# A change to a kernel

A Trainium2 kernel in Tile. Each change is traced through the code before it is run; then its result is given, and at the end why.

## The inputs

From the reference program:

~~~python
D_MODEL = 2048
BATCH = 1
SEQ = 256
DEPTH = 2
N_MEM = 256
N_MIXERS = 2
N_DIFF_LAYERS = (DEPTH + 1) // 2
N_MLA_LAYERS = DEPTH // 2
ROPE_THETA = 500000.0
Q_BLOCK = 128
EPS = 1e-6
DA_HEAD_DIM = 128
DA_HEADS = D_MODEL // (2 * DA_HEAD_DIM)
DA_ROT = DA_HEAD_DIM // 4
MLA_NOPE = 128
MLA_ROPE = 64
MLA_V = 128
MLA_HEADS = D_MODEL // MLA_V
MLA_Q_LORA = D_MODEL // 4
MLA_KV_LORA = D_MODEL // 4
CA_HEADS = 4
CA_HEAD_DIM = 128
D_FF = 4 * D_MODEL
kernel_name = "hybrid_diffattn_mla_memxattn_sqrelu"
_drawn_inputs = setup_inputs
def setup_inputs(seed: int = 0) -> dict:
    key = jax.random.key(seed)
    ks = jax.random.split(key, 22)
    D = D_MODEL
    return {
        "x": _normal(ks[0], (BATCH, SEQ, D), 1.0),
        "mem": _normal(ks[1], (BATCH, N_MEM, D), 1.0),
        "positions": jnp.broadcast_to(jnp.arange(SEQ, dtype=jnp.int32), (BATCH, SEQ)),
        "attn_norm": _gain(ks[2], (DEPTH, D)),
        "cross_norm": _gain(ks[3], (DEPTH, D)),
        "mlp_norm": _gain(ks[4], (DEPTH, D)),
        "mem_norm": _gain(ks[5], (D,)),
        "final_norm": _gain(ks[6], (D,)),
        "da_wqkv": _normal(ks[7], (N_DIFF_LAYERS, D, 3 * D), D ** -0.5),
        "da_lambda": _normal(ks[8], (N_DIFF_LAYERS, 4, DA_HEAD_DIM), 0.1),
        "da_subln": _gain(ks[9], (N_DIFF_LAYERS, 2 * DA_HEAD_DIM)),
        "da_wo": _normal(ks[10], (N_DIFF_LAYERS, D, D), D ** -0.5),
        "mla_wdown": _normal(ks[11], (N_MLA_LAYERS, D, MLA_Q_LORA + MLA_KV_LORA + MLA_ROPE), D ** -0.5),
        "mla_q_norm": _gain(ks[12], (N_MLA_LAYERS, MLA_Q_LORA)),
        "mla_kv_norm": _gain(ks[13], (N_MLA_LAYERS, MLA_KV_LORA)),
        "mla_wuq": _normal(ks[14], (N_MLA_LAYERS, MLA_Q_LORA, MLA_HEADS * (MLA_NOPE + MLA_ROPE)), MLA_Q_LORA ** -0.5),
        "mla_wukv": _normal(ks[15], (N_MLA_LAYERS, MLA_KV_LORA, MLA_HEADS * (MLA_NOPE + MLA_V)), MLA_KV_LORA ** -0.5),
        "mla_wo": _normal(ks[16], (N_MLA_LAYERS, MLA_HEADS * MLA_V, D), (MLA_HEADS * MLA_V) ** -0.5),
        "ca_wq": _normal(ks[17], (DEPTH, D, CA_HEADS * CA_HEAD_DIM), D ** -0.5),
        "ca_wkv": _normal(ks[18], (DEPTH, D, 2 * CA_HEADS * CA_HEAD_DIM), D ** -0.5),
        "ca_wo": _normal(ks[19], (DEPTH, CA_HEADS * CA_HEAD_DIM, D), (CA_HEADS * CA_HEAD_DIM) ** -0.5),
        "mlp_wup": _normal(ks[20], (DEPTH, D, D_FF), D ** -0.5),
        "mlp_wdown": _normal(ks[21], (DEPTH, D_FF, D), D_FF ** -0.5),
    }
def setup_inputs(seed=0):
    import zlib
    import numpy as np
    out = dict(_drawn_inputs(seed))
    spreads = {}
    factors = {'cross_norm': 8.0,
     'mlp_norm': 2.703,
     'mem_norm': 8.0,
     'final_norm': 2.789,
     'da_subln': 3.83,
     'mla_q_norm': 8.0,
     'mla_kv_norm': 8.0}
    for name, (base, spread) in spreads.items():
        noise = np.random.default_rng([zlib.crc32(name.encode()), seed]).standard_normal(out[name].shape)
        drawn = base * np.exp(spread * noise) if base else spread * noise
        out[name] = __import__('jax').numpy.asarray(drawn.astype(out[name].dtype))
    for name, factor in factors.items():
        out[name] = (out[name] * factor).astype(out[name].dtype)
    return out
~~~

## The kernel

This version passes the check below. Parts that the changes do not touch are left out, as marked.

~~~python
import math
from contextlib import ExitStack
import numpy as np
import concourse.bass as bass
import concourse.tile as tile
from concourse import mybir
from concourse._compat import with_exitstack
F32 = mybir.dt.float32
F32R = mybir.dt.float32r
I32 = mybir.dt.int32
AF = mybir.ActivationFunctionType
ALU = mybir.AluOpType
AX = mybir.AxisListType
P = 128
D = 2048
S = 256
NT = 2
# ... lines 18 to 25 stand in the diff
SC_DA = 1.0 / math.sqrt(128)
SC_MLA = 1.0 / math.sqrt(192)
SC_CA = 1.0 / math.sqrt(128)
DA_ROT, MLA_ROPE = 32, 64
NF = DA_ROT // 2 + MLA_ROPE // 2
G_ATTN, G_CROSS, G_MLP, G_MEM, G_Q, G_KV, G_SUB, NG = 0, 32, 64, 96, 112, 116, 120, 122
C_ID, C_MASK, C_FREQ, NC_ = 0, 128, 256, 256 + NF
@with_exitstack
def trunk(ctx, tc, x, xT, mem, memT, positions, gcols, gfinal, lam_vecs, consts, W, out):
    nc = tc.nc
    def pool(name, bufs, space=None):
        kw = {"space": space} if space else {}
        return ctx.enter_context(tc.tile_pool(name=name, bufs=bufs, **kw))
# ... lines 39 to 49 stand in the diff
        return f"{s}_{serial[0]}"
# ... lines 51 to 60 stand in the diff
    class Task:
        def __init__(self, gen):
            self.gen = gen
            self.done = False
            self.waits = None
            self.ready = clock[0]
            self.serial = serial[0]
            side.append(self)
            self.step()
        def step(self):
            try:
                d = next(self.gen)
            except StopIteration:
                self.done = True
                side.remove(self)
                return
            if isinstance(d, Task):
                self.waits = d
            else:
                self.waits = None
                self.ready = clock[0] + d
        def due(self):
            if self.waits is not None:
                if not self.waits.done:
                    return math.inf
                self.waits = None
                self.ready = clock[0]
            return self.ready
    def pump():
        while True:
            now = [t for t in side if t.due() <= clock[0]]
            if not now:
                return
            min(now, key=lambda t: (t.ready, t.serial)).step()
    def need(tasks):
        for task in tasks:
            while not task.done:
                nxt = min(side, key=lambda t: (t.due(), t.serial))
                clock[0] = max(clock[0], nxt.due())
                nxt.step()
    class Held:
        def __init__(self, tile):
            self.tile = tile
            self.tasks = []
# ... lines 105 to 110 stand in the diff
        while not free_banks[0]:
            yield 0.5
        free_banks[0] -= 1
        return bank()
    def give_back():
        free_banks[0] += 1
    def mmul(o, stationary, moving, start, stop):
        n = 1
        for d in moving.shape[1:]:
            n *= d
        clock[0] += max(0.11, n / 2400 + 0.0133)
        return nc.tensor.matmul(o, stationary, moving, start=start, stop=stop)
    def flip(o, src):
        clock[0] += 0.109
        nc.tensor.transpose(o, src, ident)
    def f32(ap):
        return ap.bitcast(F32)
    def load(dst, src, queue=None):
        tc.keep_in_program_order((queue or nc.sync).dma_start(dst, src))
    stream = []
    def raw_tile():
        return wraw.tile([P, 4 * CH], F32, tag="raw", name=nm("raw"))
    def split_weights(src, width, pieces=2, loads=1, queue=None):
        raw = raw_tile()
        n = 4 * width
# ... lines 136 to 141 stand in the diff
            at = i * m % (n // 2)
            if at == 0:
                halves.append([whalf.tile([P, 2 * CH], F32R, tag=tag, name=nm(tag)) for tag in ("whi", "wlo")])
            hi, lo = (w[:, at : at + m] for w in halves[-1])
            r = raw[:, i * m : (i + 1) * m]
            nc.scalar.copy(hi, r)
            nc.vector.tensor_tensor(lo, r, f32(hi), ALU.subtract)
# ... lines 149 to 159 stand in the diff
        fill()
        got = ready.pop(0)
        fill()
        taken[0] += 1
# ... lines 164 to 187 stand in the diff
            for h, (hi, lo) in enumerate(take()):
                ready_unit(u)
                for t in range(NT):
                    part(u, h, hi, lo, t)
        if turns:
            parts = [(u, h, *w) for u in (n - 2, n - 1) for h, w in enumerate(take())]
            for u in (n - 2, n - 1):
                ready_unit(u)
            for t in range(NT):
                for p in parts:
                    part(*p, t)
        return ps
    def mm3(o, sh, sl, mh, ml, start, stop):
# ... lines 201 to 213 stand in the diff
    def split(dst, t, src):
        n = src.shape[1]
        hi = dst[:, 0, :n, t * P : (t + 1) * P]
# ... lines 217 to 223 stand in the diff
        for k in range(4):
            flip(pt[:, k * P : (k + 1) * P], src[:, k * P : (k + 1) * P])
        return pt.rearrange("p (k t) -> p k t", k=4)
    def given_unit(src, u, gcol):
        dst = Held(unit())
        rows = raw_tile().rearrange("p (k t) -> p k t", t=S)
        for k in (0, 2):
            load(rows[:, k : k + 2], src[:, 4 * u + k : 4 * u + k + 2, :])
            for i in (k, k + 1):
                raw, hi, gain = rows[:, i], dst[:, 0, i], g[:, gcol + 4 * u + i : gcol + 4 * u + i + 1]
# ... lines 234 to 236 left out
    def sum_squares(acc, src):
        junk = work.tile([P, CH], mybir.dt.bfloat16, tag="junk", name=nm("junk"), bufs=1)
        nc.scalar.activation(junk[:, : src.shape[1]], src, AF.Square, accum_out=acc)
    def rsqrt_mean(ss, n, count, extra=None):
# ... lines 241 to 244 left out
    def row_norm(ss, count):
        tot = small.tile([P, 1], F32, tag="tot", name=nm("tot"))
        nc.vector.tensor_reduce(tot, ss, AX.X, ALU.add)
        return rsqrt_mean(tot, 1, count)
    def times(r, c, keep_name):
        o = small.tile([P, 1], F32, tag="times", name=nm(keep_name))
        nc.vector.tensor_scalar(o, r, c, None, ALU.mult)
        return o
    class Stream:
# ... lines 254 to 260 stand in the diff
            xc = xs[t][:, c * CH : (c + 1) * CH]
            def task():
                sum_squares(self.ss[t][:, c : c + 1], xc)
                yield T_ADD
                pt = transpose4(xc, ps)
                split(self.units[c], t, scaled(pt, g[:, self.gcol + 4 * c : self.gcol + 4 * c + 4]))
                yield T_TURN
            self.units[c].run(task())
# ... lines 269 to 279 stand in the diff
        a, b = view[:, :, 0:half], view[:, :, half : 2 * half]
        c = cos.unsqueeze(1).broadcast_to([P, heads, half])
        s = sin.unsqueeze(1).broadcast_to([P, heads, half])
        m = [work.tile([P, heads, half], F32, tag=f"rope{i}", name=nm("rope"), padded_shape=[P, 4, 32], bufs=1) for i in range(2)]
        n = [work.tile([P, heads, half], F32, tag=f"rope{i + 2}", name=nm("rope"), padded_shape=[P, 4, 32], bufs=1) for i in range(2)]
        e = nc.gpsimd
        e.tensor_tensor(m[0], a, c, ALU.mult)
        e.tensor_tensor(m[1], b, s, ALU.mult)
        e.tensor_tensor(n[0], b, c, ALU.mult)
        e.tensor_tensor(n[1], a, s, ALU.mult)
        e.tensor_tensor(a, m[0], m[1], ALU.subtract)
        e.tensor_tensor(b, n[0], n[1], ALU.add)
    def heads_T(ps, t, scale, dst, rot=None, spare=False, given=None):
        def task():
            while given and not given():
                yield 0.5
            e = evacuate(ps, scale() if given else scale)
            if rot:
                cos, sin, heads, half = rot
                rope(e.rearrange("p (h d) -> p h d", h=heads), cos, sin, heads, half)
            yield T_ROT if rot else T_EV
            b = ps
            if spare:
                b = yield from side_bank()
            split(dst, t, transpose4(e, b))
            if spare:
                give_back()
            yield T_TURN
        dst.run(task())
    def values(ps, t, scale, dst):
        hi = dst[:, 0, 2 * t : 2 * t + 2, :].rearrange("p a b -> p (a b)")
        lo = dst[:, 1, 2 * t : 2 * t + 2, :].rearrange("p a b -> p (a b)")
        nc.scalar.activation(hi, ps, AF.Copy, scale=scale)
        nc.vector.scalar_tensor_tensor(lo, ps, scale, f32(hi), ALU.mult, ALU.subtract)
    def val(v, half, kb, lo, n):
        return v[:, half, 2 * kb : 2 * kb + 2, :].rearrange("p a b -> p (a b)")[:, lo : lo + n]
    def softmax(sb, n):
# ... lines 317 to 323 stand in the diff
                pr[:, i * w : (i + 1) * w], sb[:, i * w : (i + 1) * w], AF.Exp,
                bias=nmax[:, i : i + 1], accum_out=ssum[:, i : i + 1],
            )
        rs = small.tile([P, 4], F32, tag="rsum", name=nm("rsum"))
        nc.vector.reciprocal(rs[:, :n], ssum[:, :n])
        return pr, rs
# ... lines 330 to 336 stand in the diff
    def scores(sb, blocks, nk, t, causal):
        m = len(blocks)
        view = sb[:, : m * nk].rearrange("p (m k) -> p m k", m=m)
        masked = causal and nk == P
        if masked:
            mmul(view, identr, maskr.unsqueeze(1).broadcast_to([P, m, P]), True, False)
        for b, pairs in enumerate(blocks):
            n = len(pairs)
            for i, (q, qi, mh, ml) in enumerate(pairs):
                qs = slice(t * P, (t + 1) * P)
                end = b == m - 1 if masked else not causal
                mm3(view[:, b], q[:, 0, qi, qs], q[:, 1, qi, qs], mh, ml, i == 0 and not masked, i == n - 1 and end)
# ... lines 349 to 355 stand in the diff
            pr, rs = softmax(sb, len(heads))
            nc.vector.tensor_tensor(
                pr.rearrange("p (h k) -> p h k", k=nk), pr.rearrange("p (h k) -> p h k", k=nk),
                rs[:, : len(heads)].unsqueeze(2).broadcast_to([P, len(heads), nk]), ALU.mult,
            )
            yield T_SM
            pt = transpose4(pr, sb)
            nb = nk // P
            for p in range(heads[0] // 2, heads[-1] // 2 + 1):
                at = (2 * p - heads[0]) * nb
                src = pt[:, at : at + 2 * nb].rearrange("p (h b) q -> p h b q", b=nb)
                hi = pTs[p][:, 0, :, :nb, t * P : (t + 1) * P]
# ... lines 368 to 380 left out
        def result(p, po):
            hi = dst[:, 0, 2 * p : 2 * p + 2, :]
            src = po.rearrange("p (h q) -> p h q", h=2)
# ... lines 384 to 386 left out
        def task():
            for i in inputs:
                yield i
            blocks = []
            if causal:
                blocks.append(Task(probs(0, range(4), P)))
                yield 2.7
            for p in range(2):
                for t in range(1 if causal else 0, NT):
                    blocks.append(Task(probs(t, range(2 * p, 2 * p + 2), S)))
                    yield 1.3
            for b in blocks:
                yield b
            if causal:
                for p in range(2):
                    po = yield from side_bank()
                    for i in range(2):
                        for kb in range(2):
                            weighted(po, p, i, kb, PASSES, kb == 0, kb == 1)
                    result(p, po)
                    give_back()
                    yield 1.3
            else:
                pos_ = []
                for p in range(2):
                    pos_.append((yield from side_bank()))
                while not v():
                    yield 0.5
                for kb, passes in ((0, PASSES), (1, PASSES[:2]), (1, PASSES[2:])):
                    for p in range(2):
                        for i in range(2):
                            weighted(pos_[p], p, i, kb, passes, kb == 0 and i == 0, passes == PASSES[2:] and i == 1)
                for p in range(2):
                    result(p, pos_[p])
                    give_back()
            yield T_TURN
        dst.run(task())
    def attend_diff(q, k, v, dst, coef, subcols):
        def block(t, heads, out):
# ... lines 426 to 430 left out
            pr, rs = softmax(sb, n)
            nc.vector.tensor_tensor(rs[:, :n], rs[:, :n], coef[:, :n], ALU.mult)
            a = work.tile([P, S], F32, tag="a", name=nm("a"))
            for i in range(len(heads)):
                p0 = pr[:, 2 * i * nk : (2 * i + 1) * nk]
                p1 = pr[:, (2 * i + 1) * nk : (2 * i + 2) * nk]
# ... lines 437 to 440 left out
            pT = prob_T(a, 2, sb)
# ... lines 442 to 447 left out
            for i, h in enumerate(heads):
                for kb in range(nb):
                    blk = slice((i * nb + kb) * P, (i * nb + kb + 1) * P)
                    mm3(
                        po[:, h * S : (h + 1) * S], pT[:, 0, blk], pT[:, 1, blk],
                        val(v, 0, kb, h * S, S), val(v, 1, kb, h * S, S), kb == 0, kb == nb - 1,
                    )
        def normed(t, blocks, out):
            for b in blocks:
                yield b
            po = out[0]
            ss = small.tile([P, 2], F32, tag="ss2", name=nm("ss2"))
# ... lines 460 to 466 stand in the diff
            )
            yield T_NORM
            split(dst, t, scaled(transpose4(os, po), subcols))
            give_back()
            yield T_TURN
        def task():
            for i in q.tasks + k.tasks:
                yield i
            out = [[], []]
            b0 = Task(block(0, (0, 1), out[0]))
            yield 4.0
            b1 = Task(block(1, (0,), out[1]))
            n0 = Task(normed(0, [b0], out[0]))
            yield 4.0
            b2 = Task(block(1, (1,), out[1]))
            yield Task(normed(1, [b1, b2], out[1]))
            yield n0
        dst.run(task())
    def plan_k(name, n, width=CH, start=0):
        plan.extend((name, start + i, width) for i in range(n))
    def plan_rows(name, g):
        plan.extend((name, 4 * c + g, CH) for c in range(4))
    plan_k("da_wqkv", 24)
    for gi in range(1, 4):
        plan_rows("da_wo", gi - 1)
        if gi < 3:
            plan_k("da_wqkv", 12, start=12 * (gi + 1))
    plan_k("ca_wkv0", 4)
    plan_rows("da_wo", 3)
    def plan_cross(l):
        plan_k(f"ca_wq{l}", 4)
# ... lines 498 to 506 stand in the diff
    plan_k("mla_wdown_end", 4, 320)
    def plan_mla(gi):
        plan.append(("mla_uq_rope", gi, 256))
        plan.append(("mla_uq", gi, CH))
        plan.append(("mla_ukv", 2 * gi, CH))
        plan.append(("mla_ukv", 2 * gi + 1, CH))
# ... lines 513 to 530 left out
    for _ in range(WARM):
        nc.tensor.matmul(idle, blank[:, :P], blank, start=True, stop=True)
    acts = []
# ... lines 534 to 542 left out
    ang, turn = (
        work.tile([P, 4, 32], F32, tag=f"rope{i}", name=n, bufs=1)
# ... lines 545 to 551 left out
    def x_pieces(at, n):
        for t, c in [(t, c) for t in range(NT) for c in range(4)][at : at + n]:
            xc = xs[t][:, c * CH : (c + 1) * CH]
# ... lines 555 to 560 left out
        norm.rstd = [row_norm(norm.ss[t], D)[:, 0:1] for t in range(NT)]
# ... lines 562 to 564 left out
    def tables():
# ... lines 566 to 577 left out
        nc.vector.scalar_tensor_tensor(ang, ang, math.pi / 2.0, turn, ALU.add, ALU.add)
        nc.vector.tensor_scalar(ang, ang, PI_LE, -PI_LE, ALU.min, ALU.max)
        nc.scalar.activation(cos, ang, AF.Sin)
        lv = lamv.rearrange("p (a b) d -> p a b d", b=2)
        nc.vector.tensor_tensor(lp, lv[:, :, 0, :], lv[:, :, 1, :], ALU.mult)
        nc.vector.tensor_reduce(ls, lp, AX.X, ALU.add)
        nc.scalar.activation(ls, ls, AF.Exp)
        nc.vector.memset(coef, 1.0)
        nc.vector.tensor_tensor(coef[:, 1:2], ls[:, 1:2], ls[:, 0:1], ALU.subtract)
        nc.vector.tensor_scalar(coef[:, 1:2], coef[:, 1:2], -LAMBDA_INIT, None, ALU.add)
# ... lines 588 to 601 stand in the diff
            k = keep.tile([P, 1], F32, name=nm("memr"))
            nc.vector.tensor_copy(k, r[:, 0:1])
            mem_rstd.append(k)
    def keep2(rs, scale, tag):
        o = []
        for t in range(NT):
            k = small.tile([P, 1], F32, tag=tag, name=nm(tag), bufs=4)
            nc.vector.tensor_scalar(k, rs[t], scale, None, ALU.mult)
            o.append(k)
        return o
    def mem_keys(m):
        mk = Held(unit())
        ps = matmul_chunk(m)
# ... lines 615 to 617 left out
    def mem_values(m):
        mv = unit()
        ps = matmul_chunk(m, turns=True)
        for t in range(NT):
# ... lines 622 to 628 stand in the diff
                add_residual(t, c, ps[t])
                nxt.feed(c, t, ps[t])
        return nxt
    def project_group(o, nxt=None, each=None):
        for c in range(4):
# ... lines 634 to 636 left out
            for t in range(NT):
                add_residual(t, c, ps[t])
                if nxt:
                    nxt.feed(c, t, ps[t])
    def attention(project, attend, mid, gcol):
        held = project(0)
        last = None
        m = []
        for gi in range(4):
# ... lines 646 to 652 left out
            last = o
        mk = mem_keys(m)
        nxt = Stream(gcol)
        project_group(last, nxt)
        return nxt, m, mk
    def cross(l, norm, m, mk):
# ... lines 659 to 661 left out
        ps = matmul_chunk(a)
        for t in range(NT):
            heads_T(ps[t], t, rq[t], q)
        o = Held(unit())
        mv = []
        attend4(
            lambda h, nk: [(q, h, mk[:, 0, h, :], mk[:, 1, h, :])], q.tasks + mk.tasks,
            lambda: mv[0] if mv else None, o, False,
        )
        mv.append(mem_values(m))
        return project_out([o], G_MLP + 16 * l)
    def mlp(l, norm, gnext):
# ... lines 674 to 709 stand in the diff
    hooks[2] = lambda: x_pieces(0, 1)
    hooks[3] = lambda: x_pieces(1, 1)
    hooks[4] = lambda: x_pieces(2, 2)
# ... lines 713 to 715 left out
    def project_diff(gi):
        q, k, v = Held(unit()), Held(unit()), unit()
        for i, dst in enumerate((q, k)):
            ps = matmul_chunk(acts)
# ... lines 720 to 724 left out
        ps = matmul_chunk(acts)
# ... lines 726 to 733 left out
    )
    norm = cross(0, norm, m, mk)
    norm = mlp(0, norm, G_ATTN + 16)
# ... lines 737 to 743 stand in the diff
            nc.scalar.activation(es[t][:, at : at + n], ps[t][:, lo : lo + n], AF.Copy, scale=rk[t])
    def latent(es, gcol):
        dst = Held(unit())
        rs = []
        def task(t):
            yield T_EV
            b = yield from side_bank()
            split(dst, t, scaled(transpose4(es[t], b), g[:, gcol : gcol + 4]))
            give_back()
            yield T_TURN
        for t in range(NT):
            ss = small.tile([P, 1], F32, tag="ssl", name=nm("ssl"))
            sum_squares(ss, es[t])
            rs.append(rsqrt_mean(ss, 1, CH)[:, 0:1])
# ... lines 758 to 764 stand in the diff
    ps = matmul_chunk(acts, LAT)
    latent_piece(eq, LAT, ps, 0, CH - LAT)
    latent_piece(ekv, 0, ps, CH - LAT, 2 * LAT - CH)
    cq, rs = latent(eq, G_Q)
    rq = keep2(rs, SC_MLA, "rq")
    ps = matmul_chunk(acts, 320)
# ... lines 771 to 777 stand in the diff
    ckv, rs = latent(ekv, G_KV)
    rkv = keep2(rs, 1.0, "rkv")
    def shared_key():
# ... lines 781 to 785 left out
        b = yield from side_bank()
        for t in range(NT):
            pt = b[:, 2 * t * P : 2 * (t + 1) * P]
# ... lines 789 to 794 left out
    def project_latent(gi):
        qr, q, k, v = Held(half_unit()), Held(unit()), Held(unit()), unit()
        ps = matmul_chunk([cq], 256)
        def rotated(ps):
# ... lines 799 to 805 left out
            for t in range(NT):
                pt = b[:, 2 * t * P : 2 * (t + 1) * P]
# ... lines 808 to 814 left out
        ps = matmul_chunk([cq])
# ... lines 816 to 819 left out
        ps = matmul_chunk([ckv])
        for t in range(NT):
            heads_T(ps[t], t, rkv[t], k, spare=True)
        ps = matmul_chunk([ckv])
# ... lines 824 to 826 left out
    def attend_latent(held, o):
        qr, q, k, v = held
        attend4(
            lambda h, nk: [
                (q, h, k[:, 0, h, :nk], k[:, 1, h, :nk]),
                (qr, h // 2, krope[:, 0, h % 2, :nk], krope[:, 1, h % 2, :nk]),
            ],
            qr.tasks + q.tasks + k.tasks + krope.tasks, v, o, True,
        )
    norm, m, mk = attention(project_latent, attend_latent, lambda gi: None, G_CROSS + 16)
    norm = cross(1, norm, m, mk)
# ... lines 838 to 844 stand in the diff
        if c < 3:
            nc.gpsimd.tensor_tensor(xs[t][:, cc], xs[t][:, cc], gf[:, cc], ALU.mult)
            return
        r = row_norm(ss[t], D)
        for i in (3, 0, 1, 2):
            cc = slice(i * CH, (i + 1) * CH)
            y = xs[t][:, cc]
            if i == 3:
                nc.vector.scalar_tensor_tensor(y, y, r[:, 0:1], gf[:, cc], ALU.mult, ALU.mult)
            elif i == 2:
                nc.vector.tensor_scalar(y, y, r[:, 0:1], None, ALU.mult)
# ... lines 856 to 862 stand in the diff
    K, N = w.shape
    a = w.reshape(K // CH, 4, P, N // width, width)
    a = a.transpose(3, 0, 2, 1, 4)
    return np.ascontiguousarray(a).reshape(-1, P, 4 * width)
def _pack_down(w):
    return np.concatenate([_pack(b) for b in np.split(w, MLP_BLOCKS)])
def _layout(i):
    f = {k: np.asarray(v) for k, v in i.items()}
# ... lines 871 to 890 left out
    cols = np.concatenate([np.arange(m * D + gi * CH, m * D + (gi + 1) * CH) for gi in range(4) for m in range(3)])
# ... lines 892 to 928 left out
~~~

## The check

Each version is built for the chip and then run in the instruction-level simulator with its race detector on. The run must end, and the outputs must be finite and agree with the reference within bounds. A version can fail by a data race, a semaphore race, a deadlock, NaN or inf, wrong values, a read of memory that it has not written, or a refusal by the build. The simulator fills memory that was never written with NaN and refuses most reads of bytes that still belong to an earlier tile. Tile gives a tile its slot at its first write; tiles of one tag take their slots in the order in which the code first writes them, while other ready work may be reordered; a deadlock over slots is found when the kernel is built.

## Change 1, to the kernel above

~~~diff
--- before.py
+++ after.py
@@ -18,8 +18,10 @@
 CH = 512
 EPS = 1e-6
 WARM = 16
-RAWS = 4
-MLP_BLOCKS = 4
+RAWS = 6
+MLP_BLOCKS = 8
+SEVEN = (1, 3, 5, 7)
+EVS = 7
 T_EV, T_TURN, T_ROT, T_SM, T_SQ, T_ADD, T_NORM = 2.6, 2.6, 9.0, 6.5, 4.4, 2.2, 4.5
 NEG = -1.0e30
 LAMBDA_INIT = 0.8 - 0.6 * math.exp(-0.3 * 0)
@@ -39,11 +41,10 @@
     keep = pool("keep", 1)
     wraw = pool("wraw", RAWS)
     whalf = pool("whalf", 4)
-    units = pool("units", 10)
+    units = pool("units", 12)
     work = pool("work", 2)
-    small = pool("small", 6)
-    ps_mm = pool("ps_mm", 4, bass.MemoryType.PSUM)
-    ps_ax = pool("ps_ax", 4, bass.MemoryType.PSUM)
+    small = pool("small", 3)
+    banks = pool("banks", 8, bass.MemoryType.PSUM)
     serial = [0]
     def nm(s):
         serial[0] += 1
@@ -51,10 +52,9 @@
     def unit():
         return units.tile([P, 2, 4, S], F32R, tag="unit", name=nm("unit"))
     def half_unit():
-        return units.tile([P, 2, 2, S], F32R, tag="half", name=nm("half"), bufs=3)
+        return units.tile([P, 2, 2, S], F32R, tag="half", name=nm("half"), bufs=2)
     def bank(tag="ax"):
-        p = ps_mm if tag == "mm" else ps_ax
-        return p.tile([P, CH], F32, tag=tag, name=nm(tag))
+        return banks.tile([P, CH], F32, tag="bank", name=nm(tag))
     clock = [0.0]
     side = []
     free_banks = [4]
@@ -105,6 +105,8 @@
         def run(self, gen):
             self.tasks.append(Task(gen))
             return self
+        def get(self, half, kk, t):
+            return self.tile[:, half, kk, t * P : (t + 1) * P]
         def __getitem__(self, i):
             return self.tile[i]
     def side_bank():
@@ -136,6 +138,8 @@
         m = n // loads
         for i in range(loads):
             load(raw[:, i * m : (i + 1) * m], src[:, i * m : (i + 1) * m], queue)
+        return halves_of(raw, n, pieces)
+    def halves_of(raw, n=4 * CH, pieces=2):
         m = n // pieces
         halves = []
         for i in range(pieces):
@@ -149,11 +153,15 @@
         return halves
     plan = []
     ready = []
-    AHEAD = 3
+    AHEAD = 4
     def fill():
         while len(ready) < AHEAD and plan:
-            name, i, width = plan.pop(0)
-            ready.append(split_weights(W[name][i, :, : 4 * width], width))
+            job = plan.pop(0)
+            if callable(job):
+                ready.append(job())
+            else:
+                name, i, width = job
+                ready.append(split_weights(W[name][i, :, : 4 * width], width))
     taken = [0]
     hooks = {}
     def take():
@@ -164,24 +172,22 @@
         if taken[0] in hooks:
             hooks[taken[0]]()
         return got
+    def unit_part(o, a, h, hi, lo, t, first, last):
+        width = o.shape[-1]
+        for k in range(2):
+            kk = 2 * h + k
+            ah, al = a.get(0, kk, t), a.get(1, kk, t)
+            wh = hi[:, k * width : (k + 1) * width]
+            wl = lo[:, k * width : (k + 1) * width]
+            mmul(o, ah, wh, first and kk == 0, False)
+            mmul(o, ah, wl, False, False)
+            mmul(o, al, wh, False, last and kk == 3)
+        pump()
     def matmul_chunk(acts, width=CH, turns=False):
         ps = [bank("mm") for _ in range(NT)]
         n = len(acts)
         def part(u, h, hi, lo, t):
-            o = ps[t][:, :width]
-            a = acts[u]
-            for k in range(2):
-                kk = 2 * h + k
-                first = u == 0 and kk == 0
-                last = u == n - 1 and kk == 3
-                ah = a[:, 0, kk, t * P : (t + 1) * P]
-                al = a[:, 1, kk, t * P : (t + 1) * P]
-                wh = hi[:, k * width : (k + 1) * width]
-                wl = lo[:, k * width : (k + 1) * width]
-                mmul(o, ah, wh, first, False)
-                mmul(o, ah, wl, False, False)
-                mmul(o, al, wh, False, last)
-            pump()
+            unit_part(ps[t][:, :width], acts[u], h, hi, lo, t, u == 0, u == n - 1)
         def ready_unit(u):
             need(acts[u].tasks)
         for u in range(n - 2 if turns else n):
@@ -201,13 +207,13 @@
         mmul(o, sh, mh, start, False)
         mmul(o, sh, ml, False, False)
         mmul(o, sl, mh, False, stop)
-    const = keep.tile([P, NC_], F32, name="const")
+    const = work.tile([P, NC_], F32, tag="ev", name="const", padded_shape=[P, CH], bufs=EVS)
     g = keep.tile([P, NG], F32, name="g")
     pos = keep.tile([P, NT], I32, name="pos")
-    lamv = work.tile([P, 4, P], F32, tag="ev", name="lamv", bufs=6)
+    lamv = work.tile([P, 4, P], F32, tag="ev", name="lamv", bufs=EVS)
     xs = [keep.tile([P, D], F32, name=f"x{t}") for t in range(NT)]
-    ident = const[:, C_ID : C_ID + P]
     identr = keep.tile([P, P], F32R, name="identr")
+    ident = f32(identr)
     maskr = keep.tile([P, P], F32R, name="maskr")
     mhalf = keep.tile([P, 1], F32, name="mhalf")
     nc.vector.memset(mhalf, -0.5)
@@ -217,7 +223,7 @@
         nc.scalar.copy(hi, src)
         nc.vector.tensor_tensor(dst[:, 1, :n, t * P : (t + 1) * P], src, f32(hi), ALU.subtract)
     def scaled(src, cols):
-        tmp = work.tile([P, 4, P], F32, tag="xg", name=nm("xg"))
+        tmp = work.tile([P, 4, P], F32, tag="ev", name=nm("xg"), bufs=EVS)
         nc.vector.tensor_tensor(tmp, src, cols.unsqueeze(2).broadcast_to([P, 4, P]), ALU.mult)
         return tmp
     def transpose4(src, pt):
@@ -254,7 +260,7 @@
         def __init__(self, gcol):
             self.gcol = gcol
             self.units = {}
-            self.ss = [small.tile([P, 4], F32, tag="ss", name=nm("ss")) for _ in range(NT)]
+            self.ss = [small.tile([P, 4], F32, tag="ss", name=nm("ss"), bufs=6) for _ in range(NT)]
         def feed(self, c, t, ps):
             if c not in self.units:
                 self.units[c] = Held(unit())
@@ -269,11 +275,66 @@
         def done(self):
             self.rstd = [row_norm(self.ss[t], D)[:, 0:1] for t in range(NT)]
             return [self.units[c] for c in range(4)]
+    class Forms(Stream):
+        def __init__(self, gcol):
+            super().__init__(gcol)
+            self.raw = [raw_tile().rearrange("p (k t) -> p k t", t=P) for _ in range(NT)]
+            self.forms = {}
+        def form(self, key):
+            if key not in self.forms:
+                self.forms[key] = Held(unit().rearrange("p a k (h t) -> p a (k h) t", t=P))
+            return self.forms[key]
+        def halves(self, key, x, src):
+            f = self.form(key)
+            hi = f[:, 0, 4 * x : 4 * x + 4]
+            nc.scalar.copy(hi, src)
+            nc.vector.tensor_tensor(f[:, 1, 4 * x : 4 * x + 4], src, f32(hi), ALU.subtract)
+        def feed(self, c, t, ps):
+            xc = xs[t][:, c * CH : (c + 1) * CH]
+            def task():
+                sum_squares(self.ss[t][:, c : c + 1], xc)
+                yield T_ADD
+                pt = transpose4(xc, ps)
+                rows = self.raw[t][:, 4 * c : 4 * c + 4]
+                cols = g[:, self.gcol + 4 * c : self.gcol + 4 * c + 4]
+                nc.vector.tensor_tensor(rows, pt, cols.unsqueeze(2).broadcast_to([P, 4, P]), ALU.mult)
+                self.halves((t, c // 2), c % 2, rows)
+                yield T_TURN
+            self.form((t, c // 2)).run(task())
+        def sums(self):
+            for key in [(t, h) for t in range(NT) for h in range(2)]:
+                for task in self.forms[key].tasks:
+                    yield task
+            for x in range(2):
+                a11, a12, a21, a22 = (self.raw[t][:, 8 * h + 4 * x : 8 * h + 4 * x + 4] for t in range(NT) for h in range(2))
+                for key, o, p, q, op in (
+                    ("s1", a22, a21, a22, ALU.add), ("s3", a21, a11, a21, ALU.subtract),
+                    ("s2", a22, a22, a11, ALU.subtract), ("s4", a12, a12, a22, ALU.subtract),
+                ):
+                    nc.vector.tensor_tensor(o, p, q, op)
+                    self.halves(key, x, o)
+                yield T_TURN
+        def done(self):
+            self.rstd = [row_norm(self.ss[t], D)[:, 0:1] for t in range(NT)]
+            keys = ("s1", "s2", "s3", "s4")
+            task = Task(self.sums())
+            for key in keys:
+                self.form(key).tasks.append(task)
+            return self
+        def unit_of(self, u):
+            return FormUnit(self, u)
+    class FormUnit:
+        def __init__(self, forms, u):
+            self.tiles = [forms.form((t, u // 2)) for t in range(NT)]
+            self.at = 4 * (u % 2)
+            self.tasks = [k for f in self.tiles for k in f.tasks]
+        def get(self, half, kk, t):
+            return self.tiles[t][:, half, self.at + kk]
     def add_residual(t, c, ps):
         xc = xs[t][:, c * CH : (c + 1) * CH]
         nc.vector.tensor_tensor(xc, xc, ps, ALU.add)
     def evacuate(ps, scale):
-        e = work.tile([P, CH], F32, tag="ev", name=nm("ev"), bufs=6)
+        e = work.tile([P, CH], F32, tag="ev", name=nm("ev"), bufs=EVS)
         nc.scalar.activation(e[:, : ps.shape[1]], ps, AF.Copy, scale=scale)
         return e
     def rope(view, cos, sin, heads, half):
@@ -317,7 +378,7 @@
         w = CH // n
         nmax = small.tile([P, 4], F32, tag="nmax", name=nm("nmax"))
         ssum = small.tile([P, 4], F32, tag="ssum", name=nm("ssum"))
-        pr = work.tile([P, CH], F32, tag="p", name=nm("p"), bufs=3)
+        pr = work.tile([P, CH], F32, tag="ev", name=nm("p"), bufs=EVS)
         nc.vector.tensor_reduce(nmax[:, :n], sb.rearrange("p (n k) -> p n k", n=n), AX.X, ALU.max, negate=True)
         for i in range(n):
             nc.scalar.activation(
@@ -330,7 +391,7 @@
     def prob_T(src, n, pt):
         for i in range(n):
             flip(pt[:, i * P : (i + 1) * P], src[:, i * P : (i + 1) * P])
-        o = work.tile([P, 2, CH], F32R, tag="pT", name=nm("pT"), padded_shape=[P, 2, 4 * S])
+        o = raw_tile().bitcast(F32R)[:, : 2 * CH].rearrange("p (a c) -> p a c", a=2)
         nc.scalar.copy(o[:, 0, : n * P], pt[:, : n * P])
         nc.vector.tensor_tensor(o[:, 1, : n * P], pt[:, : n * P], f32(o[:, 0, : n * P]), ALU.subtract)
         return o
@@ -349,7 +410,7 @@
             if causal and not masked:
                 mmul(view[:, b, t * P :], identr, maskr, False, True)
     def attend4(score_pairs, inputs, v, dst, causal):
-        pTs = [work.tile([P, 2, 2, 2, S], F32R, tag="pT", name=nm("pT")) for _ in range(2)]
+        pTs = [raw_tile().bitcast(F32R).rearrange("p (a b c d) -> p a b c d", a=2, b=2, c=2) for _ in range(2)]
         def probs(t, heads, nk):
             sb = yield from side_bank()
             scores(sb, [score_pairs(h, nk) for h in heads], nk, t, causal)
@@ -460,7 +521,7 @@
             for h in range(2):
                 sum_squares(ss[:, h : h + 1], po[:, h * S : (h + 1) * S])
             r = rsqrt_mean(ss, 2, S)
-            os = work.tile([P, CH], F32, tag="p", name=nm("os"), bufs=3)
+            os = work.tile([P, CH], F32, tag="ev", name=nm("os"), bufs=EVS)
             nc.vector.tensor_tensor(
                 os.rearrange("p (h d) -> p h d", h=2), po.rearrange("p (h d) -> p h d", h=2),
                 r[:, 0:2].unsqueeze(2).broadcast_to([P, 2, S]), ALU.mult,
@@ -498,9 +559,113 @@
         plan_k(f"ca_wkv{l}", 4, start=4)
         plan_k(f"ca_wo{l}", 4)
     def plan_mlp(l):
-        for b in range(MLP_BLOCKS):
-            plan_k(f"mlp_wup{l}", 16, start=16 * b)
-            plan_k(f"mlp_wdown{l}", 16, start=16 * b)
+        plan.extend(j for item in mlp_lines[l] for j in item.jobs)
+    class Chunk:
+        def __init__(self, l, kind, blocks, c):
+            self.kind, self.blocks, self.c = kind, blocks, c
+            if kind == "up":
+                self.all = [(f"mlp_wup{l}", 4 * (2 * blocks[0] + c) + u, CH) for u in range(4)]
+            else:
+                self.all = [(f"mlp_wdown{l}", 8 * b + 2 * c + u, CH) for b in blocks for u in range(2)]
+        def items(self):
+            return [Item(self, u, [job]) for u, job in enumerate(self.all)]
+    class Item:
+        def __init__(self, of, u, jobs):
+            self.of, self.u, self.jobs = of, u, jobs
+    class Seven:
+        ORDER = ("p1", "p5"), ("p3", "p7", "p6", "p2", "p4")
+        A = {"p1": (0, 0), "p2": (0, 1), "p3": "s4", "p4": (1, 1), "p5": "s1", "p6": "s2", "p7": "s3"}
+        def __init__(self, l, b):
+            self.l, self.b = l, b
+            self.raw = {}
+            self.banks = {}
+        def fetch(self, i, j, x):
+            raw = raw_tile()
+            load(raw, W[f"mlp_wup{self.l}"][4 * (2 * self.b + j) + 2 * i + x])
+            return raw
+        def job(self, p, x):
+            def run():
+                r = self.raw
+                if p == "p1":
+                    r["11"] = o = self.fetch(0, 0, x)
+                elif p == "p5":
+                    o = self.fetch(0, 1, x)
+                    nc.vector.tensor_tensor(o, o, r.pop("11"), ALU.subtract)
+                elif p == "p3":
+                    r["22"] = o = self.fetch(1, 1, x)
+                elif p == "p7":
+                    r["t3"] = o = self.fetch(0, 1, x)
+                    nc.vector.tensor_tensor(o, r.pop("22"), o, ALU.subtract)
+                elif p == "p6":
+                    r["t2"] = o = self.fetch(0, 0, x)
+                    nc.vector.tensor_tensor(o, r.pop("t3"), o, ALU.add)
+                elif p == "p2":
+                    r["21"] = o = self.fetch(1, 0, x)
+                else:
+                    o = r.pop("t2")
+                    nc.vector.tensor_tensor(o, o, r.pop("21"), ALU.subtract)
+                return halves_of(o)
+            return run
+        def items(self):
+            return [Item(self, (p, x), [self.job(p, x)]) for group in self.ORDER for x in range(2) for p in group]
+        def products(self, a, u, copied, out):
+            p, x = u
+            form = a.form(self.A[p])
+            need(form.tasks)
+            if x == 0:
+                self.banks[p] = bank("pr")
+            o = self.banks[p]
+            for h, (hi, lo) in enumerate(take()):
+                for k in range(2):
+                    kk = 4 * x + 2 * h + k
+                    wh, wl = (w[:, k * CH : (k + 1) * CH] for w in (hi, lo))
+                    mmul(o, form[:, 0, kk], wh, kk == 0, False)
+                    mmul(o, form[:, 0, kk], wl, False, False)
+                    mmul(o, form[:, 1, kk], wh, False, kk == 7)
+                pump()
+            if x == 0:
+                return
+            def add(o, p, q, op=ALU.add):
+                nc.vector.tensor_tensor(o, p, q, op)
+            c, b = copied, self.banks
+            if p in ("p1", "p5"):
+                c[p] = work.tile([P, CH], F32, tag="ev", name=nm(p), bufs=EVS)
+                nc.scalar.copy(c[p], o)
+            elif p == "p6":
+                u2, c12 = (work.tile([P, CH], F32, tag="ev", name=nm("u"), bufs=EVS) for _ in range(2))
+                add(u2, b["p6"], c["p1"])
+                add(c["p5"], b["p7"] if False else u2, c["p5"])
+                add(c12, b["p3"], c["p5"])
+                out(0, 1, c12)
+                add(c["p5"], b["p7"], c["p5"])
+                out(1, 1, c["p5"])
+                add(u2, b["p7"], u2)
+                c["u3"] = u2
+            elif p == "p2":
+                add(c["p1"], b["p2"], c["p1"])
+                out(0, 0, c["p1"])
+            elif p == "p4":
+                add(c["u3"], c["u3"], b["p4"], ALU.subtract)
+                out(1, 0, c["u3"])
+    def mlp_line(l):
+        def up(b):
+            return [i for c in range(2) for i in Chunk(l, "up", [b], c).items()]
+        def down(blocks):
+            return [i for c in range(4) for i in Chunk(l, "down", blocks, c).items()]
+        line = up(0)
+        waiting = [0]
+        for b in SEVEN:
+            rest = down(waiting) + (up(b + 1) if b < 7 else [])
+            seven = Seven(l, b).items()
+            i = 0
+            for k, item in enumerate(rest):
+                while i < len(seven) and i * (len(rest) - 3) / len(seven) <= k:
+                    line.append(seven[i])
+                    i += 1
+                line.append(item)
+            waiting = [b, b + 1] if b < 7 else [b]
+        return line + down(waiting)
+    mlp_lines = {l: mlp_line(l) for l in range(2)}
     plan_cross(0)
     plan_mlp(0)
     plan_k("mla_wdown", 8, 3 * P)
@@ -588,14 +753,14 @@
         nc.vector.tensor_copy(coef[:, 3:4], coef[:, 1:2])
         for i in range(2):
             nc.vector.tensor_scalar(gsub[:, 2 * i : 2 * i + 2], g[:, G_SUB : G_SUB + 2], 1.0 - LAMBDA_INIT, None, ALU.mult)
-        nc.scalar.copy(identr, ident)
+        nc.scalar.copy(identr, const[:, C_ID : C_ID + P])
         nc.scalar.copy(maskr, const[:, C_MASK : C_MASK + P])
     mem_rstd = []
     def mem_norm():
         for t in range(NT):
-            ss = small.tile([P, 4], F32, tag="ss", name=nm("ss"))
+            ss = small.tile([P, 4], F32, tag="ss", name=nm("ss"), bufs=6)
             for c in range(4):
-                mt = work.tile([P, CH], F32, tag="xg", name=nm("memrow"), padded_shape=[P, 4 * P])
+                mt = work.tile([P, CH], F32, tag="ev", name=nm("memrow"), padded_shape=[P, 4 * P], bufs=EVS)
                 load(mt, mem[t * P : (t + 1) * P, c * CH : (c + 1) * CH])
                 sum_squares(ss[:, c : c + 1], mt)
             r = row_norm(ss, D)
@@ -622,7 +787,7 @@
             values(ps[t], t, mem_rstd[t], mv)
         return mv
     def project_out(acts_o, gcol):
-        nxt = Stream(gcol)
+        nxt = Forms(gcol)
         for c in range(4):
             ps = matmul_chunk(acts_o)
             for t in range(NT):
@@ -674,36 +839,71 @@
         a = norm.done()
         rstd = keep2(norm.rstd, 1.0, "r1")
         hid = {}
-        def up(b):
-            hid[b] = []
-            for c in range(4):
-                dst = Held(unit())
-                ps = matmul_chunk(a)
-                def task(t, ps, dst):
-                    r = work.tile([P, CH], F32, tag="ev", name=nm("ev"), bufs=6)
-                    nc.scalar.activation(r, ps, AF.Relu, scale=rstd[t])
-                    nc.gpsimd.tensor_tensor(r, r, r, ALU.mult)
-                    yield T_SQ
-                    split(dst, t, transpose4(r, ps))
-                    yield T_TURN
-                for t in range(NT):
-                    dst.run(task(t, ps[t], dst))
-                hid[b].append(dst)
-        def down(b, nxt=None):
-            for c in range(4):
-                ps = matmul_chunk(hid[b], turns=nxt is not None and c == 3)
-                for t in range(NT):
-                    add_residual(t, c, ps[t])
+        chunk = {}
+        copied = {}
+        def out(b, c, t, r, spare, wait):
+            if (b, c) not in hid:
+                hid[b, c] = Held(unit())
+            dst = hid[b, c]
+            def task():
+                nc.scalar.activation(r, r, AF.Relu, scale=rstd[t]) if spare is None else None
+                nc.gpsimd.tensor_tensor(r, r, r, ALU.mult)
+                yield wait
+                pt = yield from side_bank()
+                split(dst, t, transpose4(r, pt))
+                yield T_TURN
+                give_back()
+            dst.run(task())
+        def finish_chunk(of, ps, nxt):
+            for t in range(NT):
+                if of.kind == "up":
+                    r = work.tile([P, CH], F32, tag="ev", name=nm("ev"), bufs=EVS)
+                    nc.scalar.activation(r, ps[t], AF.Relu, scale=rstd[t])
+                    out(of.blocks[0], of.c, t, r, ps[t], T_SQ)
+                else:
+                    add_residual(t, of.c, ps[t])
                     if nxt is not None:
-                        nxt(c, t, ps[t])
-        for b in range(MLP_BLOCKS):
-            up(b)
-            if b < MLP_BLOCKS - 1:
-                down(b)
+                        nxt(of.c, t, ps[t])
+        def acts_of(of):
+            if of.kind == "up":
+                return [a.unit_of(u) for u in range(4)]
+            return [hid[b, c] for b in of.blocks for c in range(2)]
+        def run(line, nxt=None):
+            for item in line:
+                of = item.of
+                if isinstance(of, Seven):
+                    of.products(
+                        a, item.u, copied,
+                        lambda t, c, r, b=of.b: out(b, c, t, r, None, T_SQ + 3.0),
+                    )
+                    continue
+                n = len(of.all)
+                if nxt is not None and of.c == 3:
+                    if item.u == 0:
+                        finish_chunk(of, matmul_chunk(acts_of(of), turns=True), nxt)
+                    continue
+                if item.u == 0:
+                    chunk["ps"] = [bank("mm") for _ in range(NT)]
+                    chunk["acts"] = acts_of(of)
+                act = chunk["acts"][item.u]
+                need(act.tasks)
+                for h, (hi, lo) in enumerate(take()):
+                    for t in range(NT):
+                        unit_part(chunk["ps"][t], act, h, hi, lo, t, item.u == 0, item.u == n - 1)
+                if item.u == n - 1:
+                    finish_chunk(of, chunk["ps"], nxt)
+        line = mlp_lines[l]
+        tail = sum(len(i.of.all) == 2 and i.of.kind == "down" and i.of.blocks == [7] for i in line if not isinstance(i.of, Seven))
+        limit = free_banks[0] - 1
+        free_banks[0] -= limit
+        run(line[:-tail])
+        def last(nxt):
+            free_banks[0] += limit
+            run(line[-tail:], nxt)
         if gnext is None:
-            return down
+            return last
         nxt = Stream(gnext)
-        down(b, nxt.feed)
+        last(nxt.feed)
         return nxt
     da_scales = []
     hooks[1] = lambda: load(const, consts)
@@ -737,7 +937,7 @@
     acts = norm.done()
     rk = keep2(norm.rstd, 1.0, "r1")
     hm = MLA_ROPE // 2
-    krope = Held(half_unit())
+    krope = Held(raw_tile().bitcast(F32R)[:, : 4 * S].rearrange("p (a k t) -> p a k t", a=2, k=2))
     LAT = 3 * P
     def latent_piece(es, at, ps, lo, n):
         for t in range(NT):
@@ -758,7 +958,7 @@
             dst.run(task(t))
         return dst, rs
     def latent_rows():
-        return [work.tile([P, CH], F32, tag="ev", name=nm("lat"), bufs=6) for _ in range(NT)]
+        return [work.tile([P, CH], F32, tag="ev", name=nm("lat"), bufs=EVS) for _ in range(NT)]
     eq, ekv = latent_rows(), latent_rows()
     ps = matmul_chunk(acts, LAT)
     latent_piece(eq, 0, ps, 0, LAT)
@@ -771,7 +971,7 @@
     latent_piece(ekv, 2 * LAT - CH, ps, 0, 2 * P)
     ropes = []
     for t in range(NT):
-        e = work.tile([P, 2, P], F32, tag="kr", name=nm("kr"))
+        e = work.tile([P, 2, P], F32, tag="a", name=nm("kr"))
         nc.vector.memset(e, 0.0)
         nc.scalar.activation(e[:, 0, 0:64], ps[t][:, 2 * P : 2 * P + 64], AF.Copy, scale=rk[t])
         ropes.append(e)
@@ -838,7 +1038,7 @@
     down = mlp(1, norm, None)
     gf = f32(unit()).rearrange("p a b c -> p (a b c)")
     load(gf, gfinal)
-    ss = [small.tile([P, 4], F32, tag="ss", name=nm("ss")) for _ in range(NT)]
+    ss = [small.tile([P, 4], F32, tag="ss", name=nm("ss"), bufs=6) for _ in range(NT)]
     def finish(c, t, ps):
         cc = slice(c * CH, (c + 1) * CH)
         sum_squares(ss[t][:, c : c + 1], xs[t][:, cc])
@@ -856,7 +1056,7 @@
             else:
                 nc.scalar.activation(y, y, AF.Copy, scale=r[:, 0:1])
             nc.sync.dma_start(out[t * P : (t + 1) * P, cc], y)
-    down(MLP_BLOCKS - 1, finish)
+    down(finish)
 def _pack(w, cols=None, width=CH):
     if cols is not None:
         w = w[:, cols]
~~~

### Trace

1. Hunks in order.
   - Constants: `RAWS` 4→6, `MLP_BLOCKS` 4→8, new `SEVEN` and `EVS = 7`.
   - Pools: `units` 10→12, `small` 6→3, one 8-bank PSUM pool under tag "bank", "half" 3→2.
   - `Held.get`, `halves_of`, `AHEAD = 4`, callable plan jobs and `unit_part`.
   - `const` moves to tag "ev"; `ident = f32(identr)`; `scaled`, `pr`, `os` and memory rows also move to "ev".
   - `Forms`/`FormUnit`: eight activation forms and two raw tiles. pT tiles move to tag "raw".
   - `Chunk`, `Item`, `Seven` and `mlp_line`: a seven-product 2x2 multiply for up blocks 1, 3, 5, 7.
   - `mlp` is rewritten; `krope` moves to "raw", "kr" joins "a", and `finish` is called through `last`.

2. SBUF space, as a difference in bytes per partition. raw +16384, units +16384, half -4096, ev +2048, xg -4096, p -6144, pT -16384, kr -2048, const -1216: total +832. `small` loses three slots of 32 bytes in each default tag. The visible ones are tot, nmax, ssum, rsum, ss2 and ssl, so -576, with `rsqrt_mean`'s hidden tags on top. Growth is at most 256 bytes before the hidden tags are subtracted. The visible tiles already come to about 224448 bytes in the passing version, so its builder limit is not 208 KiB. The full total cannot be formed; nothing printed shows an overflow.

3. Is the algebra right? `sums` gives s1=A21+A22, s3=A11-A21, s2=s1-A11, s4=A12-s2. Each in-place write comes after the old value's last use: a21 is overwritten by s3 after s1 read it. Weights: p5 is B12-B11, p7 is B22-B12, p6 is p7's result + B11, p4 is that minus B21. Outputs: C11=P1+P2; U2=P1+P6; C12=P3+U2+P5; C22=U2+P5+P7; C21=U2+P7-P4. These are the Winograd identities. The odd `b["p7"] if False else u2` evaluates to `u2`, which is correct.

4. Indices. `fetch` uses 4*(2b+j)+2i+x: column chunk 2b+j, K block 2i+x, matching `_pack`. For b=7, j=i=x=1 this is 63, the last row. Down: 8*b+2*c+u; `_pack_down` makes 8 blocks of 4 columns by 2 K blocks, last index 63. A form holds 8 slices of 128; `kk = 4*x + 2*h + k` runs 0 to 7, and `feed` puts chunk c into form c//2 at 4*(c%2). `FormUnit.at` agrees. Closed.

5. The line. b=1: `rest` is 8 down + 8 up; Seven item i enters when i*13/14 <= k, the last (12.07) at k=13. b=3 and 5: rest is 24, factor 1.5, the last at k=20. b=7: rest is 16, the last at k=13. Every `hid` block is therefore created before its down. `tail` counts items with blocks [7]: 8, the last down. For c==3 with `nxt`, u=0 calls `matmul_chunk(turns=True)`, which takes both weights, and u=1 is skipped. Takes match jobs.

6. Units: do more than 12 live? Forms are 8. During down([1,2]) four hid units live: exactly 12. Block 3's first output is at p6 x=1, i=11, 16.5 <= k, so k=17, after the down items 0-15. For b=7 it comes at k=11 while hid 5 and 6 live: 14 if all forms lived. By then s1-s4, (0,0) and (1,0) have had their last reads; two forms + 4 + 2 = 8. The tail's Stream units come after the last form read. Closed.

7. PSUM. The second group opens p3, p7, p6, p2, p4: 5 banks. One chunk holds 2, and `limit = free_banks[0] - 1` leaves one side bank: 8. p1 and p5 are copied out at their x=1 items, before p3 opens. Each product owns a whole bank, so its start flag at kk=0 clears no other group's bits, as the Trainium skill's PSUM page requires. Each `add` has at most one PSUM input, which that page allows; the gpsimd square reads SBUF only.

8. Raw slots: can prefetch deadlock? `whalf` holds two weights, so with w0 being consumed and w1..w4 ready, w2, w3 and w4 can sit in raw. Forms add 2: 5 of 6. With "11" also held and Forms still live it is 6 of 6, and p5's subtract waits on nothing else. In group 2, t2 and 21 are the most held; p4 reuses t2's tile. In the first three groups of MLA attention krope + two pTs + three weights = 6, exactly enough. The pT release needs flips, banks and v, not another raw. No cycle is visible.

9. Tag "ev", 7 slots. At p6 x=1: p1, p5, u2, c12 and at most two relu rows: 6. Latent start: eq and ekv hold 4, plus two scaled temporaries: 6. In causal attention, up to three `pr` plus several evacuated heads may exceed 7 in code order. In `attend4` a `pr` is released by flips into its own already held bank. In MLP the side bank's holder finishes with `split` into a hid unit, which step 6 shows is available. No cycle found.

10. `ident` now comes from `identr`, written at the end of the tables code. Could a flip read it earlier? The early activations come through transposed loads (`given_unit`), and rotated `heads_T` reads cos, written earlier in that same stretch. The calls placing `tables` are left out. The printed order shows no earlier flip. The rounded copy of 0 and 1 is exact.

11. `small` with 3 slots. `nmax`, `ssum` and `rsum` are consumed before `yield T_SM`. `ss` keeps 6, and `keep2` has bufs=4. The tags in `rsqrt_mean` are left out; if four such scales lived through the diff groups, three slots would deadlock. Nothing printed shows four.

12. `krope`: raw has 2048 columns, the view takes 1024 as 2x2x256, which fits every index in `krope[:, 0, h % 2, :nk]`. The pT views of `attend4` use 2048 columns. `kr` and `a` are both 1024 bytes, and "a" is otherwise used only in the first layer. The `FormUnit.tasks` snapshot is taken after all feeds, and s-forms get the `sums` task before `need(form.tasks)`.

13. Weighing. No certain fault follows. The remaining exposure is a slot cycle in the merged tags "ev", "raw" and `small`, then a few bytes of SBUF. The riskiest new access is the long-lived set of five product banks beside chunk and side banks; `free_banks[0] -= limit` closes it at exactly 8. The forecast is that the version passes.

Verdict before the run: it passes the check (chance of passing: 69 in 100).

### Result

The version passed the check.

## Why change 1 passed

A near version deadlocked:

~~~text
DeadlockException: Deadlock detected!
Tile unit_1109_5762 (needed by I-5819, InstTensorCopy from kernel.py::222) is waiting for a slot of tag 'unit' of pool 'units' (bufs=11); all of that tag's slots are held by unit_1060_5480, unit_1067_5523, unit_1075_5558, unit_829_4253, unit_831_4257, unit_849_4367, unit_851_4371, unit_866_4440, unit_867_4441, unit_868_4442, unit_869_4443.
Tile whi_1138_5900 (needed by I-5902, InstTensorCopy from kernel.py::150) is waiting for a slot of tag 'whi' of pool 'whalf' (bufs=4); all of that tag's slots are held by whi_1126_5835, whi_1128_5839, whi_1133_5877, whi_1135_5881.
[cut]
~~~

From that version to this one (the hunks that bear on the fault; 12 others are left out):

~~~diff
--- before.py
+++ after.py
@@ -41,5 +42,5 @@
     wraw = pool("wraw", RAWS)
     whalf = pool("whalf", 4)
-    units = pool("units", 11)
+    units = pool("units", 12)
     work = pool("work", 2)
     small = pool("small", 3)
~~~

The tightest place is tag "unit". Each MLP holds eight form tiles, keys `(t, h)` and "s1" to "s4". Until the last seven-product block most of them still have readers in later blocks. Each hidden block takes two more tiles. `waiting = [b, b + 1]` makes one down pass read two blocks, so four hidden tiles must exist beside the eight forms. That is 12 slots, and the passing kernel has `units = pool("units", 12)`.

The near version has `units = pool("units", 11)`. Its message lists eight older holders: unit_829, 831, 849 and 851 are likely the four `(t, h)` forms, and unit_866 to unit_869 likely "s1" to "s4". Three younger ones, 1060, 1067 and 1075, are likely hidden units. unit_1109, needed by I-5819 at the hi copy of `split`, is then the twelfth. No earlier hidden tile can be released before the down pass, which needs the missing one, and the forms wait for blocks that come after it. The wait for whi_1138 is likely the weight prefetch stalled behind that. The message is cut, so the rest of the cycle is not shown.

The rule comes from the message and the code: live tiles of one tag may not exceed its `bufs`. Tile found this while building, so no program reached a chip.

The trace in hindsight. The forecast was right. Step 6 decided it: eight forms plus four hidden units, "exactly 12", and its b=7 count of 8 also recomputes. Step 13 named the product banks as the riskiest access, while the near run shows the unit count has no spare slot; the bank sum of 5 + 2 + 1 = 8 still recounts. The pass settles, for build and simulator, the doubts on SBUF space in step 2, on "raw" and "ev" cycles in steps 8 and 9, and on `small` in step 11. Steps 2, 10 and 11 leaned on left-out lines, and steps 8 and 9 closed on no cycle being found rather than on a full count.

To carry over. When a block schedule lets one pass consume two blocks while shared operand tiles stay live, count every live tile of the tag at the moment the last input of that pass is first written, and compare the count with `bufs`.
